# A change to a kernel

A Trainium2 kernel in raw Bass for eight cores. Each change is traced through the code before it is run; then its result is given, and at the end why.

## The inputs

From the reference program:

~~~python
D_MODEL = 1024
BATCH = 8
SEQ = 2048
DEPTH = 1
CHUNK = 64
Q_BLOCK = 128
HEAD_DIM = 64
N_HEADS_DIFF = D_MODEL // 256
DIFF_V_DIM = 2 * HEAD_DIM
N_HEADS_CHUNK = D_MODEL // 128
LEFT_CHUNKS = 8
BAND = (LEFT_CHUNKS + 1) * CHUNK
REL_CLIP = 128
N_MEM = 256
N_HEADS_MEM = 4
MEM_HEAD_DIM = D_MODEL // N_HEADS_MEM
D_FF = 4 * D_MODEL
ROPE_THETA = 10000.0
LN_EPS = 1e-5
NEG_INF = -1e30
DEEPNORM_ALPHA = (2.0 * DEPTH) ** 0.25
DEEPNORM_BETA = (8.0 * DEPTH) ** -0.25
W_DIFF_QK = N_HEADS_DIFF * 2 * HEAD_DIM
W_DIFF_V = N_HEADS_DIFF * DIFF_V_DIM
W_CHUNK = N_HEADS_CHUNK * HEAD_DIM
MIX_WIDTH = W_DIFF_V + W_CHUNK
IN_SPLITS = [W_DIFF_QK, W_DIFF_QK, W_DIFF_V, W_CHUNK, W_CHUNK, W_CHUNK]
IN_WIDTH = sum(IN_SPLITS)
def setup_inputs(seed: int = 0) -> dict:
    key = jax.random.key(seed)
    ks = jax.random.split(key, 24)
    f32 = jnp.float32
    beta = DEEPNORM_BETA
    x = jax.random.normal(ks[0], (BATCH, SEQ, D_MODEL), f32)
    mem = jax.random.normal(ks[1], (BATCH, N_MEM, D_MODEL), f32)
    start = jax.random.randint(ks[2], (BATCH, 1), 0, 64, dtype=jnp.int32) * CHUNK
    positions = (start + jnp.arange(SEQ, dtype=jnp.int32)[None, :]).astype(jnp.int32)
    col_scale = jnp.concatenate([
        jnp.ones((2 * W_DIFF_QK,), f32), jnp.full((W_DIFF_V,), beta, f32),
        jnp.ones((2 * W_CHUNK,), f32), jnp.full((W_CHUNK,), beta, f32)])
    w_in = jax.random.normal(ks[3], (DEPTH, D_MODEL, IN_WIDTH), f32) * (D_MODEL ** -0.5) * col_scale
    diff_lambda = jax.random.normal(ks[4], (DEPTH, 4, HEAD_DIM), f32) * 0.1
    subln_g = 1.0 + 0.02 * jax.random.normal(ks[5], (DEPTH, DIFF_V_DIM), f32)
    rel_bias = 0.2 * jax.random.normal(ks[6], (DEPTH, N_HEADS_CHUNK, 2 * REL_CLIP + 1), f32)
    w_o = jax.random.normal(ks[7], (DEPTH, MIX_WIDTH, D_MODEL), f32) * (MIX_WIDTH ** -0.5) * beta
    ln1_g = 1.0 + 0.02 * jax.random.normal(ks[8], (DEPTH, D_MODEL), f32)
    ln1_b = 0.02 * jax.random.normal(ks[9], (DEPTH, D_MODEL), f32)
    w_mq = jax.random.normal(ks[10], (DEPTH, D_MODEL, D_MODEL), f32) * (D_MODEL ** -0.5)
    w_mk = jax.random.normal(ks[11], (DEPTH, D_MODEL, D_MODEL), f32) * (D_MODEL ** -0.5)
    w_mv = jax.random.normal(ks[12], (DEPTH, D_MODEL, D_MODEL), f32) * (D_MODEL ** -0.5) * beta
    w_mo = jax.random.normal(ks[13], (DEPTH, D_MODEL, D_MODEL), f32) * (D_MODEL ** -0.5) * beta
    ln2_g = 1.0 + 0.02 * jax.random.normal(ks[14], (DEPTH, D_MODEL), f32)
    ln2_b = 0.02 * jax.random.normal(ks[15], (DEPTH, D_MODEL), f32)
    w_up = jax.random.normal(ks[16], (DEPTH, D_MODEL, D_FF), f32) * (D_MODEL ** -0.5) * beta
    w_down = jax.random.normal(ks[17], (DEPTH, D_FF, D_MODEL), f32) * (D_FF ** -0.5) * beta
    ln3_g = 1.0 + 0.02 * jax.random.normal(ks[18], (DEPTH, D_MODEL), f32)
    ln3_b = 0.02 * jax.random.normal(ks[19], (DEPTH, D_MODEL), f32)
    return {"x": x, "mem": mem, "positions": positions, "w_in": w_in,
            "diff_lambda": diff_lambda, "subln_g": subln_g, "rel_bias": rel_bias,
            "w_o": w_o, "ln1_g": ln1_g, "ln1_b": ln1_b,
            "w_mq": w_mq, "w_mk": w_mk, "w_mv": w_mv, "w_mo": w_mo,
            "ln2_g": ln2_g, "ln2_b": ln2_b, "w_up": w_up, "w_down": w_down,
            "ln3_g": ln3_g, "ln3_b": ln3_b}
~~~

## The kernel

This version passes the check below. Parts that the changes do not touch are left out, as marked.

~~~python
import math
from contextlib import ExitStack
import numpy as np
import ml_dtypes
import concourse.bass as bass
import concourse.mybir as mybir
from concourse.bass_utils import run_bass_kernel_spmd
F32 = mybir.dt.float32
BF16 = mybir.dt.bfloat16
I32 = mybir.dt.int32
AF = mybir.ActivationFunctionType
ALU = mybir.AluOpType
S_LEN = 2048
D = 1024
NT = 16
NG = 4
KC = 8
ALPHA = 2.0 ** 0.25
LAMBDA_INIT = 0.8 - 0.6 * math.exp(0.0)
LN_EPS = 1e-5
MASK_NEG = -1.0e4
CW1 = 6.28125
CW2 = 2.0 * math.pi - 6.28125
TWO_PI = 2.0 * math.pi
ARENA_BYTES = 210944
DIFF_UNITS = [(g, h, i) for g in range(8) for h in range(4) for i in range(g + 1)]
def chunk_kts(G):
    return list(range(max(0, 4 * G - 4), 4 * G + 4))
def chunk_geom(G, kt):
    q0 = G * 512
    return max(0, q0 - 128 * kt), min(640, q0 + 512 - 128 * kt)
def psum_plan():
    plan = {}
    used = [0] * 8
    turn = [0]
    def take(key, b=None):
        if b is None:
            b = turn[0] % 8
            turn[0] += 1
        used[b] += 1
        plan[key] = (b, used[b])
    for t in range(NT):
        take(("xtr", t))
        take(("va", t))
    for t in range(NT):
        take(("vb", t))
    for c in range(8, 16):
        for g in range(NG):
            take(("qk", c, g))
    for half in range(2):
        last = None
        for c in range(4 * half, 4 * half + 4):
            for g in range(NG):
                take(("qk", c, g))
                if last is not None:
                    take(("perm",) + last)
                last = (c, g)
        take(("perm",) + last)
    for n, (g, h, i) in enumerate(DIFF_UNITS):
        take(("ds", n), 2 * (n % 2))
        if i == g:
            take(("do", g, h), 4)
    for g in range(8):
        take(("dt", g), 6)
    n = 0
    for hp in range(4):
        for G in range(NG):
            for kt in chunk_kts(G):
                take(("cs", hp, G, kt), 2 + 2 * (n % 3))
                n += 1
            for i in range(2):
                take(("co", hp, G, i), i)
    turn[0] = 0
    def proj_ln(name):
        for j in range(2):
            for t in range(NT):
                take((name, j, t))
                if j == 1 and t >= 4:
                    take((name + "tr", t - 4))
        for t in range(NT - 4, NT):
            take((name + "tr", t))
    proj_ln("wo")
    for mt in range(2):
        take(("memtr", mt))
    for c in range(8):
        for g in range(NG):
            take(("qm", c, g))
    for c in range(8):
        take(("km", c))
    for j in range(2):
        for mt in range(2):
            take(("vm", j, mt))
    def cross_s(i):
        for mt in range(2):
            take(("xs", i, mt))
    cross_s(0)
    for i in range(16):
        if i < 15:
            cross_s(i + 1)
        take(("xz", i))
        for ec in range(2):
            take(("xo", i, ec))
    proj_ln("mo")
    def up(fg, g):
        for fc in range(4):
            take(("up", fg, fc, g))
    def down(fg, t):
        for half in range(2):
            take(("dn", fg, t, half))
    for fg in range(8):
        if fg < 7:
            for g in range(NG):
                up(fg, g)
            for t in range(NT):
                down(fg, t)
        else:
            up(fg, 0)
            for g in range(NG):
                if g + 1 < NG:
                    up(fg, g + 1)
                for t in range(4 * g, 4 * g + 4):
                    down(fg, t)
    return plan, used
def build_program():
    nc = bass.Bass("TRN2", target_bir_lowering=False)
    def din(name, shape, dt=F32):
        return nc.dram_tensor(name, list(shape), dt, kind="ExternalInput").ap()
    x_d = din("x", [S_LEN, D])
    mem_d = din("mem", [256, D])
    pos_d = din("posb", [128, S_LEN], I32)
    w_in_d = din("w_in", [D, 3072])
    w_o_d = din("w_o", [D, D])
    w_mq_d = din("w_mq", [D, D])
    w_mk_d = din("w_mk", [D, D])
    w_mv_d = din("w_mv", [D, D])
    w_mo_d = din("w_mo", [D, D])
    w_up_d = din("w_up", [D, 4096])
    w_dn_d = din("w_down", [4096, D])
    lam_d = din("lamb", [128, 256])
    subg_d = din("subg", [128, 128])
    bt_d = din("bt", [8, 128, 256])
    btc_d = din("btc", [128, 16])
    lnp_d = din("lnp", [3, 2, 128, D])
    cf_d = din("cf32", [128, 8])
    cb_d = din("cbf", [128, 256], BF16)
    out_d = nc.dram_tensor("out", [S_LEN, D], F32, kind="ExternalOutput").ap()
    plan, _ = psum_plan()
    with ExitStack() as st:
        AR = st.enter_context(nc.sbuf_tensor("arena", [128, ARENA_BYTES // 4], F32))
        PSALL = st.enter_context(nc.psum_tensor("psall", [128, 8 * 512], F32))
        PS = [PSALL[:, i * 512:(i + 1) * 512] for i in range(8)]
        def pspair(b0):
            return PSALL[:, b0 * 512:(b0 + 2) * 512].rearrange("p (t n) -> p t n", t=2)
        def sem(name):
            return st.enter_context(nc.semaphore(name))
        top = [0]
        def f32(n):
            a = (top[0] + 31) // 32 * 32
            top[0] = a + 4 * n
            assert top[0] <= ARENA_BYTES, top[0]
            return AR[:, a // 4:a // 4 + n]
        def bf16(n):
            return f32(n // 2).bitcast(BF16)
# ... lines 164 to 168 left out
        ACTT = actt_flat.rearrange("p (c t) -> p c t", c=KC)
# ... lines 170 to 179 left out
        QKT = bf16(16 * S_LEN).rearrange("p (c t) -> p c t", c=16)
        VA = bf16(NT * 4 * 130).rearrange("p (t h e) -> p t h e", t=NT, h=4)
        VB = bf16(NT * 8 * 128).rearrange("p (t h e) -> p t h e", t=NT, h=8)
# ... lines 183 to 191 left out
        BT = bt_flat.rearrange("p (h j) -> p h j", h=8)
# ... lines 193 to 207 left out
        X = f32(NT * D).rearrange("p (t n) -> p t n", t=NT)
        GB = f32(2 * D).rearrange("p (a n) -> p a n", a=2)
# ... lines 210 to 214 left out
        QMT = bf16(KC * S_LEN).rearrange("p (c t) -> p c t", c=KC)
        KMT = bf16(KC * 256).rearrange("p (c t) -> p c t", c=KC)
        MEMT = bf16(KC * 256).rearrange("p (c t) -> p c t", c=KC)
        VM = bf16(2 * D).rearrange("p (t n) -> p t n", t=2)
        MB = bf16(2 * D).rearrange("p (t n) -> p t n", t=2)
# ... lines 220 to 271 left out
        def wcols(k):
            return ring[k % 3].rearrange("p (k n) -> p k n", k=8)
        def wrows(k):
            return ring[k % 3].rearrange("p (k n) -> p k n", k=4)
        turn_of = {}
        n_turn = 80 + NT
        for key in ([("memtr", mt) for mt in range(2)] + [("qm", c, g) for c in range(8) for g in range(NG)]
                    + [("km", c) for c in range(8)] + [("vm", j, mt) for j in range(2) for mt in range(2)]):
            n_turn += 1
            turn_of[key] = "act" if n_turn % 2 else "dve"
        cross_groups = [(h, G) for h in range(4) for G in range(NG)]
        block = st.enter_context(nc.Block())
# ... lines 284 to 315 left out
        def _(e):
            def piece(k):
                if k >= 3:
                    b, u = plan[last_of[k - 3]]
                    e.wait_ge(full[b], u)
                kind, w_d, off = pieces[k]
                if kind == "c":
                    dst, src = wcols(k), w_d[:, off:off + 512]
                else:
                    dst, src = wrows(k), w_d[off:off + 512, :]
                e.dma_start(out=dst, in_=src.rearrange("(k p) n -> p k n", p=128)).then_inc(s_w[k % 3], 16)
            def beta(ln, t):
                if ln == 2 and t % 2 == 1:
                    e.wait_ge(s_nrm, 2 * NT + t + 1)
                    e.tensor_tensor(X[:, t, :], X[:, t, :], GB[:, 0, :], ALU.mult).then_inc(s_gamp, 1)
                    e.wait_ge(s_gamp, (t + 1) // 2)
                else:
                    e.wait_ge(s_gam, NT * ln + t + 1 if ln < 2 else 2 * NT + t // 2 + 1)
                if t == 0:
                    e.wait_ge(s_gb, 16 * (ln + 1))
                e.tensor_tensor(X[:, t, :], X[:, t, :], GB[:, 1, :], ALU.add).then_inc(s_aff, 1)
# ... lines 337 to 339 left out
                    e.wait_ge(full[b], u)
                e.dma_start(out=xb[t % 2], in_=x_d[t * 128:(t + 1) * 128, :]).then_inc(s_xb[t % 2], 16)
                if t == 0:
                    piece(0)
                if t == 2:
                    piece(1)
                    piece(2)
            for k in range(3, 10):
                piece(k)
            for t in range(NT):
                beta(0, t)
            e.dma_start(out=MB, in_=mem_d.rearrange("(t p) n -> p t n", p=128)).then_inc(s_mem, 16)
            for k in range(10, 18):
                piece(k)
            for t in range(NT):
                beta(1, t)
            for k in range(18, 32):
                piece(k)
            for t in range(NT):
                beta(2, t)
        @block.tensor
        def _(e):
            def bank(key):
                b, u = plan[key]
                if u > 1:
                    e.wait_ge(free[b], u - 1)
                return b
            def piece(k):
                e.wait_ge(s_w[k % 3], 16 * (k // 3 + 1))
            def gemm(key, lhs, rhs, cols, nk=KC):
                b = bank(key)
                for kc in range(nk):
                    i = e.matmul(PS[b][:, 0:cols], lhs(kc), rhs(kc), start=kc == 0, stop=kc == nk - 1)
                i.then_inc(full[b], 1)
            def feature_major(key, w, c, g):
                gemm(key, lambda kc: w[:, kc, c * 128:(c + 1) * 128],
                     lambda kc: ACTT[:, kc, g * 512:(g + 1) * 512], 512)
            def token_major(key, w, t):
                gemm(key, lambda kc: ACTT[:, kc, t * 128:(t + 1) * 128], lambda kc: w[:, kc, :], 512)
            def transposes(key, src):
                b = bank(key)
                pb = PS[b][:].bitcast(BF16)
                for c in range(KC):
                    i = e.transpose(pb[:, c * 128:(c + 1) * 128], src[:, c * 128:(c + 1) * 128], ident)
                i.then_inc(full[b], 1)
            e.wait_ge(s_cb, 16)
            for t in range(NT):
                e.wait_ge(s_xb[t % 2], 16 * (t // 2 + 1))
                transposes(("xtr", t), xb[t % 2])
                if t == 0:
                    piece(0)
                b, u = plan["xtr", t]
                e.wait_ge(free[b], u)
                token_major(("va", t), wcols(0), t)
            piece(1)
            for t in range(NT):
                token_major(("vb", t), wcols(1), t)
            for k in (2, 3):
                piece(k)
                for c in range(4):
                    for g in range(NG):
                        feature_major(("qk", 4 * k + c, g), wcols(k), c, g)
            def rotate(c, g):
                n = c * NG + g
                b2 = bank(("perm", c, g))
                e.wait_ge(s_q16, n + 1)
                e.matmul(PS[b2][:], perm, q16[n % 2], start=True, stop=True).then_inc(full[b2], 1)
            for half in range(2):
                piece(4 + half)
                for n in range(16):
                    c, g = 4 * half + n // NG, n % NG
                    feature_major(("qk", c, g), wcols(4 + half), c % 4, g)
                    if n:
                        rotate(4 * half + (n - 1) // NG, (n - 1) % NG)
                rotate(4 * half + 3, 3)
            e.wait_ge(s_rope, 32)
            e.wait_ge(s_ones, 3)
            def diff_scores(n):
                g, h, i = DIFF_UNITS[n]
                b = bank(("ds", n))
                for k in range(2):
                    kt = 2 * i + k
                    a = 128 if i == g and k == 1 else 0
                    for t in range(2):
                        rows = slice(t * 64, (t + 1) * 64)
                        m = e.matmul(PS[b + t][:, 256 * k:256 * k + 256 - a], QKT[rows, 4 + h, kt * 128:(kt + 1) * 128],
                                     QKT[rows, h, g * 256 + a:g * 256 + 256], start=True, stop=True)
                m.then_inc(full[b], 1)
            def diff_values(n):
                g, h, i = DIFF_UNITS[n]
                bo = bank(("do", g, h)) if i == 0 else 4
                b, u = plan["ds", n]
                e.wait_ge(free[b], u)
                if i == g:
                    e.wait_ge(s_msk, 4 * g + h + 1)
                for k in range(2):
                    for q in range(2):
                        if i == g and k > q:
                            continue
                        c = 256 * k + 128 * (q - k if i == g else q)
                        for t in range(2):
                            m = e.matmul(PS[bo + t][:, q * 129:(q + 1) * 129], ptp[n % 3][:, t, c:c + 128],
                                         VA[:, 2 * i + k, h, 0:129], start=i == 0 and k == 0 and q == 0, stop=False,
                                         skip_group_check=True)
                if i == g:
                    m.then_inc(full[bo], 1)
            def diff_back(g):
                b = bank(("dt", g))
                pb = PS[b][:].bitcast(BF16)
                e.wait_ge(s_y16, g + 1)
                for h in range(4):
                    for q in range(2):
                        m = e.transpose(pb[:, h * 256 + q * 128:h * 256 + q * 128 + 128], y16[g % 2][:, q, h, :], ident)
                m.then_inc(full[b], 1)
            for b in range(8):
                u = max([v[1] for k, v in plan.items() if v[0] == b and k[0] in ("qk", "perm", "vb")])
                e.wait_ge(free[b], u)
            diff_scores(0)
            for n, (g, h, i) in enumerate(DIFF_UNITS):
                if n + 1 < len(DIFF_UNITS):
                    diff_scores(n + 1)
                diff_values(n)
                if g and h == 2 and i == g:
                    diff_back(g - 1)
            diff_back(7)
            def chunk_scores(hp, G, kt):
                b = bank(("cs", hp, G, kt))
                j0, j1 = chunk_geom(G, kt)
                for i in range(2):
                    rows = slice(i * 64, i * 64 + 64)
                    m = e.matmul(PS[b + i][:, 0:j1 - j0], QKT[rows, 12 + hp, kt * 128:(kt + 1) * 128],
                                 QKT[rows, 8 + hp, 128 * kt + j0:128 * kt + j1], start=True, stop=True)
                m.then_inc(full[b], 1)
            def chunk_values(hp, G, kt, n, first, last):
                b, u = plan["cs", hp, G, kt]
                j0, j1 = chunk_geom(G, kt)
                c0 = 128 * kt + j0 - G * 512
                if first:
                    for i in range(2):
                        bank(("co", hp, G, i))
                e.wait_ge(free[b], u)
                for i in range(2):
                    h = 2 * hp + i
                    m = e.matmul(PS[i][:, c0:c0 + j1 - j0], VB[:, kt, h, :],
                                 ptp[n % 3][:, i, 0:j1 - j0], start=first, stop=False, skip_group_check=True)
                    if last:
                        m.then_inc(full[i], 1)
            for key in (("ds", 142), ("ds", 143), ("do", 7, 3), ("dt", 7)):
                b, u = plan[key]
                e.wait_ge(free[b], u)
            n = 0
            for hp in range(4):
                for G in range(NG):
                    kts = chunk_kts(G)
                    for kt in kts[:2]:
                        chunk_scores(hp, G, kt)
                    for i, kt in enumerate(kts):
                        if i + 2 < len(kts):
                            chunk_scores(hp, G, kts[i + 2])
                        chunk_values(hp, G, kt, n, i == 0, i == len(kts) - 1)
                        n += 1
            def proj_ln(name, k0):
                ln = ("wo", "mo").index(name)
                def back(t):
                    e.wait_ge(s_cast, NT * ln + t + 1)
                    transposes((name + "tr", t), xs16[t % 2])
                for j in range(2):
                    piece(k0 + j)
                    for t in range(NT):
                        token_major((name, j, t), wcols(k0 + j), t)
                        if j == 1 and t >= 4:
                            back(t - 4)
                for t in range(NT - 4, NT):
                    back(t)
            b, u = plan["co", 3, 3, 1]
            e.wait_ge(free[0], plan["co", 3, 3, 0][1])
            e.wait_ge(free[b], u)
            for b in range(2, 8, 2):
                u = max(v[1] for k, v in plan.items() if v[0] == b and k[0] in ("cs", "ds", "do", "dt"))
                e.wait_ge(free[b], u)
            proj_ln("wo", 6)
            e.wait_ge(s_mem, 16)
            for mt in range(2):
                transposes(("memtr", mt), MB[:, mt, :])
            for t in range(NT):
                b, u = plan["wotr", t]
                e.wait_ge(free[b], u)
            for j in range(2):
                piece(8 + j)
                for c in range(4):
                    for g in range(NG):
                        feature_major(("qm", 4 * j + c, g), wcols(8 + j), c, g)
            for mt in range(2):
                b, u = plan["memtr", mt]
                e.wait_ge(free[b], u)
            for j in range(2):
                w = wcols(10 + j)
                piece(10 + j)
                for c in range(4):
                    gemm(("km", 4 * j + c), lambda kc: w[:, kc, c * 128:(c + 1) * 128],
                         lambda kc: MEMT[:, kc, :], 256)
            for j in range(2):
                w = wcols(12 + j)
                piece(12 + j)
                for mt in range(2):
                    gemm(("vm", j, mt), lambda kc: MEMT[:, kc, mt * 128:(mt + 1) * 128],
                         lambda kc: w[:, kc, :], 512)
            for c in range(8):
                b, u = plan["qm", c, 3]
                e.wait_ge(free[b], u)
                b, u = plan["km", c]
                e.wait_ge(free[b], u)
            for j in range(2):
                for mt in range(2):
                    b, u = plan["vm", j, mt]
                    e.wait_ge(free[b], u)
            def cross_scores(i):
                h, G = cross_groups[i]
                for mt in range(2):
                    gemm(("xs", i, mt), lambda dc: KMT[:, 2 * h + dc, mt * 128:(mt + 1) * 128],
                         lambda dc: QMT[:, 2 * h + dc, G * 512:(G + 1) * 512], 512, 2)
            def cross_values(i):
                h, G = cross_groups[i]
                for mt in range(2):
                    b, u = plan["xs", i, mt]
                    e.wait_ge(free[b], u)
                gemm(("xz", i), lambda mt: ones_bf, lambda mt: ptm[(2 * i + mt) % 4], 512, 2)
                for ec in range(2):
                    gemm(("xo", i, ec), lambda mt: VM[:, mt, h * 256 + ec * 128:h * 256 + (ec + 1) * 128],
                         lambda mt: ptm[(2 * i + mt) % 4], 512, 2)
            cross_scores(0)
            for i in range(16):
                if i < 15:
                    cross_scores(i + 1)
                cross_values(i)
            for i in range(16):
                for ec in range(2):
                    b, u = plan["xo", i, ec]
# ... lines 578 to 582 left out
            def up(fg, g):
                for fc in range(4):
                    feature_major(("up", fg, fc, g), wcols(16 + 2 * fg), fc, g)
            def down(fg, t):
                e.wait_ge(s_sq, 16 * fg + 4 * (t // 4) + 4)
                w = wrows(17 + 2 * fg)
                for half in range(2):
                    gemm(("dn", fg, t, half), lambda fc: hts[fg % 2][:, fc, t * 128:(t + 1) * 128],
                         lambda fc: w[:, fc, half * 512:(half + 1) * 512], 512, 4)
            for fg in range(8):
                piece(16 + 2 * fg)
                if fg < 7:
# ... lines 595 to 597 left out
                    for t in range(NT):
                        down(fg, t)
                else:
                    up(fg, 0)
                    piece(17 + 2 * fg)
# ... lines 603 to 608 left out
        def _(e):
            order = [0]
            def step(i):
                i.then_inc(s_ac, 1)
                order[0] += 1
            def from_bank(key):
                b, u = plan[key]
                e.wait_ge(full[b], u)
                return b
            def evac(key, dst, src=lambda b: PS[b][:]):
                b = from_bank(key)
                e.copy(dst, src(b)).then_inc(free[b], 1)
            def evac_t(key, dst):
                b = from_bank(key)
                e.copy(dst, PS[b][:].bitcast(BF16).rearrange("p (c t) -> p c t", c=KC)).then_inc(free[b], 1)
            for t in range(NT):
# ... lines 625 to 642 left out
            def diff_exp(n):
                g, h, i = DIFF_UNITS[n]
                b = from_bank(("ds", n))
                w = 384 if i == g else 512
                e.activation(ptp[n % 3][:, :, 0:w], pspair(b)[:, :, 0:w], AF.Exp, scale=0.125).then_inc(free[b], 1)
            def diff_rstd(g):
                e.wait_ge(s_ss, g + 1)
                step(e.activation(rsd[g % 2], ssd[g % 2], AF.Ln, scale=1.0 / 128.0, bias=epsc))
                e.wait_ge(s_ac, order[0])
                e.activation(rsd[g % 2], rsd[g % 2], AF.Exp, scale=-0.5).then_inc(s_rs, 1)
            e.wait_ge(s_cf, 16)
            for n, (g, h, i) in enumerate(DIFF_UNITS):
                if g and h == 1 and i == 0:
                    diff_rstd(g - 1)
                diff_exp(n)
            diff_rstd(7)
            b, u = plan["dt", 7]
            e.wait_ge(free[b], u)
            n = 0
            nb = 0
            g = 0
            for hp in range(4):
                for G in range(NG):
                    for kt in chunk_kts(G):
# ... lines 667 to 669 left out
                        if j0 < 256:
                            nb += 1
                            e.wait_ge(s_bias, nb)
                        i = e.activation(ptp[n % 3][:, :, 0:w_plain], pspair(b)[:, :, 0:w_plain], AF.Exp, scale=0.125)
                        if w_plain < w_all:
                            i = e.activation(ptp[n % 3][:, :, w_plain:w_all], pspair(b)[:, :, w_plain:w_all], AF.Exp,
                                             scale=0.125, bias=maskb2)
                        i.then_inc(free[b], 1)
# ... lines 678 to 685 left out
            def ln_scale(ln, t):
                k = t % 3 if ln == 0 else (NT * ln + t) % 3
                mv = stats_t[:, k * 20 + 12:k * 20 + 14]
                rstd = stats_t[:, k * 20 + 14:k * 20 + 15]
# ... lines 690 to 699 left out
            def ln_cast(ln, t):
                e.wait_ge(s_aff, NT * ln + t + 1)
                if t >= 2:
                    b, u = plan[("wotr", "motr")[ln], t - 2]
                    e.wait_ge(full[b], u)
                e.copy(xs16[t % 2], X[:, t, :]).then_inc(s_cast, 1)
            def ln_back(ln, t):
                evac_t((("wotr", "motr")[ln], t), ACTT[:, :, t * 128:(t + 1) * 128])
            def norm(ln):
                for t in range(NT + 4):
                    if t >= 4:
                        ln_back(ln, t - 4)
                    if 3 <= t < NT + 3:
                        ln_cast(ln, t - 3)
                    if 1 <= t < NT + 1:
                        ln_scale(ln, t - 1)
            norm(0)
            def shared(key, dst, cols=512):
                if turn_of[key] == "act":
                    evac(key, dst, lambda b: PS[b][:, 0:cols])
            for mt in range(2):
                if turn_of["memtr", mt] == "act":
# ... lines 722 to 730 left out
            def cross_exp(i):
                for mt in range(2):
                    b = from_bank(("xs", i, mt))
                    if i >= 2:
                        bo, u = plan["xo", i - 2, 1]
                        e.wait_ge(full[bo], u)
                    e.activation(ptm[(2 * i + mt) % 4], PS[b][:], AF.Exp, scale=1.0 / 16.0).then_inc(free[b], 1)
            cross_exp(0)
            for i in range(16):
# ... lines 740 to 742 left out
                if i >= 2:
                    bo, u = plan["xo", i - 2, 1]
                    e.wait_ge(free[bo], u)
                e.activation(rzm[i % 2], PS[b][:], AF.Ln).then_inc(free[b], 1)
                e.wait_ge(free[b], plan["xz", i][1])
# ... lines 748 to 750 left out
            def relu(fg, g, n):
                for fc in range(4):
                    b = from_bank(("up", fg, fc, g))
                    if n >= 3:
                        e.wait_ge(s_sq, n - 2)
                    e.activation(rl[n % 3], PS[b][:], AF.Relu).then_inc(free[b], 1)
                    n += 1
                return n
            for fg in range(8):
                if fg < 7:
                    for g in range(NG):
                        n = relu(fg, g, n)
                else:
                    n = relu(fg, 0, n)
                    for g in range(NG):
# ... lines 766 to 771 left out
        @block.vector
        def _(e):
            order = [0]
            def step(i):
                i.then_inc(s_dv, 1)
                order[0] += 1
            def ordered():
                e.wait_ge(s_dv, order[0])
            def from_bank(key):
                b, u = plan[key]
                e.wait_ge(full[b], u)
                return b
            e.memset(ones_bf, 1.0).then_inc(s_ones, 1)
            e.memset(VA[:, :, :, 128:129], 1.0).then_inc(s_ones, 1)
            e.memset(VB[:, :, :, 64:128], 1.0).then_inc(s_ones, 1)
            pf, kf, ki = scr[0], scr[2], scr[3].bitcast(I32)
            e.wait_ge(s_cf, 16)
            for g in range(NG):
                cs = slice(g * 512, (g + 1) * 512)
                e.wait_ge(s_pos, 16 * (g + 1))
                if g:
                    e.wait_ge(s_tab, g)
                e.tensor_copy(pf, posi).then_inc(s_posu, 1)
                e.wait_ge(s_posu, g + 1)
                step(e.tensor_scalar(kf, pf, invf_lo, None, ALU.mult))
                ordered()
                step(e.scalar_tensor_tensor(pf, pf, invf, kf, ALU.mult, ALU.add))
                for which, tab in ((0, sin_t), (1, cos_t)):
                    ang = tab[:, cs]
                    ordered()
                    step(e.tensor_scalar(ang, pf, 0.0 if which == 0 else math.pi / 2, None, ALU.add))
                    ordered()
                    step(e.tensor_scalar(kf, ang, 1.0 / TWO_PI, None, ALU.mult))
                    ordered()
                    step(e.tensor_copy(ki, kf))
                    ordered()
                    step(e.tensor_copy(kf, ki))
                    ordered()
                    step(e.scalar_tensor_tensor(ang, kf, -CW1, ang, ALU.mult, ALU.add))
                    ordered()
                    step(e.scalar_tensor_tensor(ang, kf, -CW2, ang, ALU.mult, ALU.add))
                    ordered()
                    step(e.tensor_scalar(kf, ang, math.pi, -TWO_PI, ALU.is_gt, ALU.mult))
                    ordered()
                    step(e.tensor_tensor(ang, ang, kf, ALU.add))
                    ordered()
                    step(e.tensor_scalar(kf, ang, -math.pi, TWO_PI, ALU.is_lt, ALU.mult))
                    ordered()
                    i = e.tensor_tensor(ang, ang, kf, ALU.add)
                    if which == 0:
                        step(i)
                    else:
                        i.then_inc(s_tab, 1)
            e.wait_ge(s_sin, 2)
            step(e.tensor_scalar(sin_t, sin_t, sgn, None, ALU.mult))
            ordered()
            for n in range(32):
                c, g = n // NG, n % NG
                cs = slice(g * 512, (g + 1) * 512)
                b = from_bank(("qk", c, g))
                if n:
                    e.wait_ge(s_rope, n)
                else:
                    e.wait_ge(s_tab, NG)
                e.wait_ge(s_q16, n + 1)
                e.tensor_tensor(scr[0], PS[b][:], cos_t[:, cs], ALU.mult).then_inc(free[b], 1)
                b2 = from_bank(("perm", c, g))
                e.tensor_tensor(scr[1], PS[b2][:], sin_t[:, cs], ALU.mult).then_inc(free[b2], 1)
                e.wait_ge(free[b2], plan["perm", c, g][1])
                e.tensor_tensor(QKT[:, c, cs], scr[0], scr[1], ALU.add).then_inc(s_rope, 1)
            e.wait_ge(s_btin, 16)
            e.wait_ge(s_btcin, 16)
            for h in range(8):
                step(e.tensor_scalar(BT[:, h, :], BT[:, h, :], btc_all[:, h:h + 1], None, ALU.subtract))
            ordered()
            e.tensor_scalar(bt_flat, bt_flat, 8.0, None, ALU.mult).then_inc(s_bt, 1)
            e.wait_ge(s_lamin, 16)
            lp2 = lp.rearrange("p (a d) -> p a d", a=2)
            l4 = lamt.rearrange("p (a d) -> p a d", a=4)
            neglam, e1, e2 = smallf[:, 0:1], smallf[:, 1:2], smallf[:, 2:3]
            step(e.tensor_tensor(lp2[:, 0, :], l4[:, 0, :], l4[:, 1, :], ALU.mult))
            step(e.tensor_tensor(lp2[:, 1, :], l4[:, 2, :], l4[:, 3, :], ALU.mult))
            ordered()
            e.reduce_sum(e1, lp2[:, 0, :], mybir.AxisListType.X).then_inc(s_le, 1)
            e.reduce_sum(e2, lp2[:, 1, :], mybir.AxisListType.X).then_inc(s_le, 1)
            e.wait_ge(s_lx, 2)
            step(e.scalar_tensor_tensor(neglam, e2, -LAMBDA_INIT, e1, ALU.add, ALU.subtract))
            e.wait_ge(s_gin, 16)
            step(e.tensor_scalar(gbc, gbc, 1.0 - LAMBDA_INIT, None, ALU.mult))
            ordered()
            ov = pspair(4)
            rz = rzd[:, 0:4].rearrange("p (t q) -> p t q", t=2)
            rzn = rzd[:, 4:6]
            def diff_mask(n):
                b, u = plan["ds", n]
                e.wait_ge(free[b], u)
                p32 = ptp[n % 3][64:128, :, :].bitcast(F32).rearrange("p t (k n) -> p t k n", k=2)
                e.memset(p32[:, :, :, 0:32], 0.0).then_inc(s_msk, 1)
            def diff_combine(g, h):
                b = from_bank(("do", g, h))
                y = yb[g % 2]
                ordered()
                step(e.reciprocal(rz, ov[:, :, 0:258].rearrange("p t (q e) -> p t q e", q=2)[:, :, :, 128]))
                ordered()
                step(e.tensor_scalar(rzn, rz[:, 1, :], neglam, None, ALU.mult))
                for q in range(2):
                    step(e.tensor_scalar(y[:, q, h, :], ov[:, 0, q * 129:q * 129 + 128], rz[:, 0, q:q + 1], None, ALU.mult))
                ordered()
                for q in range(2):
                    m = e.scalar_tensor_tensor(y[:, q, h, :], ov[:, 1, q * 129:q * 129 + 128], rzn[:, q:q + 1],
                                               y[:, q, h, :], ALU.mult, ALU.add)
                    if q == 0:
                        step(m)
                m.then_inc(free[b], 1)
            def diff_sums(g):
                b, u = plan["do", g, 3]
                e.wait_ge(free[b], u)
                yf = yb[g % 2].rearrange("p q h e -> p (q h e)")
                step(e.tensor_tensor(ysq, yf, yf, ALU.mult))
                ordered()
                e.reduce_sum(ssd[g % 2], ysq.rearrange("p (x e) -> p x e", x=8), mybir.AxisListType.X).then_inc(s_ss, 1)
            def diff_norm(g):
                e.wait_ge(s_rs, g + 1)
                if g >= 2:
                    b, u = plan["dt", g - 2]
                    e.wait_ge(full[b], u)
                for q in range(2):
                    for h in range(4):
                        m = e.scalar_tensor_tensor(y16[g % 2][:, q, h, :], yb[g % 2][:, q, h, :],
                                                   rsd[g % 2][:, 4 * q + h:4 * q + h + 1], gbc, ALU.mult, ALU.mult)
                        if q + h < 4:
                            step(m)
                m.then_inc(s_y16, 1)
                e.wait_ge(s_y16, g + 1)
            def diff_place(g):
                b = from_bank(("dt", g))
                e.tensor_copy(ACTT[:, 0:4, g * 256:(g + 1) * 256],
                              PS[b][:].bitcast(BF16).rearrange("p (h t) -> p h t", h=4)).then_inc(free[b], 1)
            for n, (g, h, i) in enumerate(DIFF_UNITS):
                if i < g:
                    continue
                diff_mask(n)
                diff_combine(g, h)
                if g and h == 1:
                    diff_norm(g - 1)
                if h == 3:
                    if g:
                        diff_place(g - 1)
                    diff_sums(g)
            diff_norm(7)
            diff_place(7)
            e.wait_ge(s_bt, 1)
            g = 0
            for hp in range(4):
                for G in range(NG):
                    for kt in chunk_kts(G):
                        j0, j1 = chunk_geom(G, kt)
                        wa = max(0, min(j1, 256) - j0)
                        if wa:
                            b = from_bank(("cs", hp, G, kt))
                            pp = pspair(b)[:, :, 0:wa]
                            e.tensor_tensor(pp, pp, BT[:, 2 * hp:2 * hp + 2, j0:j0 + wa], ALU.add).then_inc(s_bias, 1)
                    for i in range(2):
                        rows = slice(i * 64, i * 64 + 64)
                        from_bank(("co", hp, G, i))
                        e.wait_ge(s_crz, 2 * g + i + 1)
                        e.tensor_tensor(ACTT[rows, 4 + hp, G * 512:(G + 1) * 512], PS[i][0:64, :],
                                        fs[2 * (g % 2) + i][0:64, :], ALU.mult).then_inc(free[i], 1)
                    g += 1
            def ln_stats(ln, t):
                k = t % 3 if ln == 0 else (NT * ln + t) % 3
                st6 = stats_t[:, k * 20:k * 20 + 12].rearrange("p (a b) -> p a b", a=2)
                mv = stats_t[:, k * 20 + 12:k * 20 + 14]
                negmean = stats_t[:, k * 20 + 15:k * 20 + 16]
                if NT * ln + t >= 3:
                    e.wait_ge(s_nrm, NT * ln + t - 2)
                step(e.bn_stats(st6[:, 0, :], X[:, t, 0:512]))
                step(e.bn_stats(st6[:, 1, :], X[:, t, 512:1024]))
                ordered()
                step(e.bn_aggr(mv, st6))
                ordered()
                e.tensor_scalar(negmean, mv[:, 0:1], -1.0, None, ALU.mult).then_inc(s_mv, 1)
            def ln_gamma(ln, t):
                e.wait_ge(s_nrm, NT * ln + t + 1)
                if t == 0:
                    e.wait_ge(s_gb, 16 * (ln + 1))
                e.tensor_tensor(X[:, t, :], X[:, t, :], GB[:, 0, :], ALU.mult).then_inc(s_gam, 1)
            def proj_ln(ln, name):
                for j in range(2):
                    for t in range(NT):
                        n = j * NT + t
                        b = from_bank((name, j, t))
                        dst = X[:, t, j * 512:(j + 1) * 512]
                        if ln == 0:
                            e.wait_ge(s_xin[n % 3], 16 * (n // 3 + 1))
                            e.scalar_tensor_tensor(dst, xin[n % 3], ALPHA, PS[b][:], ALU.mult, ALU.add).then_inc(free[b], 1)
                        else:
                            e.scalar_tensor_tensor(dst, dst, ALPHA, PS[b][:], ALU.mult, ALU.add).then_inc(free[b], 1)
                        if j == 1:
                            e.wait_ge(free[b], plan[name, 1, t][1])
                            ln_stats(ln, t)
                            if t >= 2:
                                ln_gamma(ln, t - 2)
                for t in (NT - 2, NT - 1):
                    ln_gamma(ln, t)
            proj_ln(0, "wo")
            def shared(key, dst, cols=512):
                if turn_of[key] == "dve":
                    b = from_bank(key)
                    e.tensor_copy(dst, PS[b][:, 0:cols]).then_inc(free[b], 1)
            for mt in range(2):
                if turn_of["memtr", mt] == "dve":
                    b = from_bank(("memtr", mt))
                    e.tensor_copy(MEMT[:, :, mt * 128:(mt + 1) * 128],
                                  PS[b][:].bitcast(BF16).rearrange("p (c t) -> p c t", c=KC)).then_inc(free[b], 1)
            for c in range(8):
                for g in range(NG):
                    shared(("qm", c, g), QMT[:, c, g * 512:(g + 1) * 512])
            for c in range(8):
                shared(("km", c), KMT[:, c, :], 256)
            for j in range(2):
                for mt in range(2):
                    shared(("vm", j, mt), VM[:, mt, j * 512:(j + 1) * 512])
            for i, (h, G) in enumerate(cross_groups):
                e.wait_ge(s_rzm, i + 1)
                for ec in range(2):
                    b = from_bank(("xo", i, ec))
                    e.tensor_tensor(ACTT[:, 2 * h + ec, G * 512:(G + 1) * 512], PS[b][:], rzm[i % 2],
                                    ALU.mult).then_inc(free[b], 1)
            proj_ln(1, "mo")
            def square(fg, g, n):
                for fc in range(4):
                    b, u = plan["up", fg, fc, g]
                    e.wait_ge(free[b], u)
                    if n >= 32 and g == 0 and fc == 0:
                        b, u = plan["dn", fg - 2, 15, 1]
                        e.wait_ge(full[b], u)
                    e.tensor_tensor(hts[fg % 2][:, fc, g * 512:(g + 1) * 512], rl[n % 3], rl[n % 3],
                                    ALU.mult).then_inc(s_sq, 1)
                    n += 1
                return n
            def accumulate(fg, t):
                for half in range(2):
                    b = from_bank(("dn", fg, t, half))
                    dst = X[:, t, half * 512:(half + 1) * 512]
                    if fg == 0:
                        if half == 0:
                            e.wait_ge(s_aff, NT + t + 1)
                        e.scalar_tensor_tensor(dst, dst, ALPHA, PS[b][:], ALU.mult, ALU.add).then_inc(free[b], 1)
                    else:
                        bp, u = plan["dn", fg - 1, t, half]
                        e.wait_ge(free[bp], u)
                        e.tensor_tensor(dst, dst, PS[b][:], ALU.add).then_inc(free[b], 1)
            def ln_gamma_even(t):
                if t % 2 == 0:
                    e.wait_ge(s_nrm, 2 * NT + t + 1)
                    e.wait_ge(s_gb, 48)
                    e.tensor_tensor(X[:, t, :], X[:, t, :], GB[:, 0, :], ALU.mult).then_inc(s_gam, 1)
            n = 0
            for fg in range(8):
                if fg < 7:
                    for g in range(NG):
                        n = square(fg, g, n)
                    for t in range(NT):
                        accumulate(fg, t)
                else:
                    n = square(fg, 0, n)
                    for g in range(NG):
# ... lines 1040 to 1106 left out
_CACHE = {}
def kernel(**inputs):
    in_maps = _prep(**inputs)
    if "nc" not in _CACHE:
        _CACHE["nc"] = build_program()
    res = run_bass_kernel_spmd(_CACHE["nc"], in_maps, core_ids=list(range(8)))
    return np.stack([r["out"] for r in res.results], axis=0).astype(np.float32)
~~~

## The check

Each version is built for the chip and then run in the instruction-level simulator with its race detector on. The run must end, and the outputs must be finite and agree with the reference within bounds. A version can fail by a data race, a semaphore race, a deadlock, NaN or inf, wrong values, a read of memory that it has not written, or a refusal by the build. The simulator fills memory that was never written with NaN and refuses most reads of bytes that still belong to an earlier tile.

## Change 1, to the kernel above

~~~diff
--- before.py
+++ after.py
@@ -59,9 +59,10 @@
     for n, (g, h, i) in enumerate(DIFF_UNITS):
         take(("ds", n), 2 * (n % 2))
         if i == g:
-            take(("do", g, h), 4)
-    for g in range(8):
-        take(("dt", g), 6)
+            take(("do", g, h), 4 + 2 * (h % 2))
+            if g and h == 2:
+                take(("dt", g - 1), 6)
+    take(("dt", 7), 6)
     n = 0
     for hp in range(4):
         for G in range(NG):
@@ -484,7 +485,7 @@
                                  ptp[n % 3][:, i, 0:j1 - j0], start=first, stop=False, skip_group_check=True)
                     if last:
                         m.then_inc(full[i], 1)
-            for key in (("ds", 142), ("ds", 143), ("do", 7, 3), ("dt", 7)):
+            for key in (("ds", 142), ("ds", 143), ("do", 7, 2), ("do", 7, 3), ("dt", 7)):
                 b, u = plan[key]
                 e.wait_ge(free[b], u)
             n = 0
@@ -859,7 +860,7 @@
             e.wait_ge(s_gin, 16)
             step(e.tensor_scalar(gbc, gbc, 1.0 - LAMBDA_INIT, None, ALU.mult))
             ordered()
-            ov = pspair(4)
+            ov2 = [pspair(4), pspair(6)]
             rz = rzd[:, 0:4].rearrange("p (t q) -> p t q", t=2)
             rzn = rzd[:, 4:6]
             def diff_mask(n):
@@ -869,6 +870,7 @@
                 e.memset(p32[:, :, :, 0:32], 0.0).then_inc(s_msk, 1)
             def diff_combine(g, h):
                 b = from_bank(("do", g, h))
+                ov = ov2[h % 2]
                 y = yb[g % 2]
                 ordered()
                 step(e.reciprocal(rz, ov[:, :, 0:258].rearrange("p t (q e) -> p t q e", q=2)[:, :, :, 128]))
@@ -910,13 +912,13 @@
             for n, (g, h, i) in enumerate(DIFF_UNITS):
                 if i < g:
                     continue
+                if g and h == 3:
+                    diff_place(g - 1)
                 diff_mask(n)
                 diff_combine(g, h)
                 if g and h == 1:
                     diff_norm(g - 1)
                 if h == 3:
-                    if g:
-                        diff_place(g - 1)
                     diff_sums(g)
             diff_norm(7)
             diff_place(7)
~~~

### Trace

1. The hunks in order.
- Plan: `take(("do", g, h), 4 + 2 * (h % 2))` moves odd-head value outputs from bank 4 (pair 4, 5) to bank 6 (pair 6, 7). `("dt", g - 1)` stays on bank 6 but is numbered after `do(g, 2)`, and `dt(7)` comes last.
- Tensor engine before the chunk phase: the list of awaited keys gains `("do", 7, 2)`.
- Vector engine: `ov` becomes `ov2 = [pspair(4), pspair(6)]`, picked by `ov2[h % 2]` in `diff_combine`.
- Vector loop: `diff_place(g - 1)` moves from after `diff_combine(g, 3)` to before `diff_mask` at `h == 3`.
- No hunk touches `diff_values` on the tensor engine.

2. Plan numbers. Let A be the use count of bank 4 before the phase and B that of bank 6. For g = 0: do(0,0) = (4, A+1), do(0,1) = (6, B+1), do(0,2) = (4, A+2), do(0,3) = (6, B+2). For g = 1: do(1,0) = (4, A+3), do(1,1) = (6, B+3), do(1,2) = (4, A+4), dt(0) = (6, B+4), do(1,3) = (6, B+5). The tensor engine issues `diff_back(g - 1)` at `g and h == 2 and i == g`, after `diff_values(n)`, so the dt position in the plan agrees with its issue order.

3. First trips, g = 0, n = 0 to 3. Each unit has i = 0 = g. The line is `bo = bank(("do", g, h)) if i == 0 else 4`, so `bo` comes from the plan: 4, 6, 4, 6. `m.then_inc(full[bo], 1)` raises full[4] to A+1, full[6] to B+1, full[4] to A+2, full[6] to B+2. The loop before `diff_scores(0)` waits for every bank's earlier uses to be freed, so bank 7, now written as `PS[bo + 1]`, is clear too. `diff_combine(0, 1)` waits full[6] ≥ B+1 and reads `pspair(6)`, which is what was written. The whole of g = 0 agrees.

4. Is the shared `rz`/`rzn` scratch at risk now that successive combines use different banks? The last `scalar_tensor_tensor` of one combine raises only `free[b]`, not `s_dv`, and reads `rzn[:, 1:2]`. The next combine rewrites `rzn` only after `ordered()` has seen its own reciprocal complete, and that reciprocal follows the old reader on the same queue. The Trainium skill's page on VectorE says the next op does not start until the pipe empties, though it warns that this is no visibility fence for a read after a write. Here the reader comes before that reciprocal on the queue and `ordered()` has seen the reciprocal complete, so the reader's bytes are already consumed. That closes it.

5. Middle trip, g = 1, h = 1: units n = 6 (i = 0) and n = 7 (i = 1). At n = 6 `bank(("do", 1, 1))` gives 6 after free[6] ≥ B+2, which `diff_combine(0, 3)` supplies. The matmuls write banks 6 and 7; `i == g` is false, so nothing is raised. At n = 7, i = 1, so the expression takes `else 4`. The matmuls go to `PS[4]` and `PS[5]`, and, since `i == g`, `m.then_inc(full[bo], 1)` raises full[4] to A+4. full[6] stays at B+2. The fixed 4 was right when every do key lived on bank 4; it is not for odd h with g ≥ 1.

6. Does the stray write at n = 7 race with `diff_combine(1, 0)` reading banks 4 and 5? Before it, the tensor engine waits `s_msk` ≥ 4·1 + 1 + 1 = 6. The sixth increment is the memset of `diff_mask(7)`, queued on the vector engine after `diff_combine(1, 0)` in full. VectorE's queue is strict FIFO with a drain between ops, so the combine's PSUM reads precede that memset's completion. No overlap follows on the printed lines, though this ordering is indirect.

7. What does the vector engine do next? After `diff_mask(7)` it enters `diff_combine(1, 1)`, whose `from_bank(("do", 1, 1))` is `e.wait_ge(full[6], B+3)`. With full[6] = B+2 it blocks. The only remaining source is the tensor engine's next increment of full[6].

8. Tensor engine after n = 7: unit n = 8 is (1, 2, 0). `bank(("do", 1, 2))` waits free[4] ≥ A+3, given by `diff_combine(1, 0)`, so it passes. Unit n = 9 is (1, 2, 1), with `i == g`, so it waits `s_msk` ≥ 4 + 2 + 1 = 7. The seventh increment belongs to `diff_mask(9)`, queued behind the blocked `diff_combine(1, 1)`. The increment of full[6] that could help, in `diff_back(0)`, comes only after `diff_values(9)`. It would raise full[6] to B+3, but it is never reached.

9. Can another engine break this? `full` in this phase is raised only by tensor-engine instructions, and `s_msk` only by `diff_mask`. The scalar engine can finish `diff_rstd(0)`, since `diff_sums(0)` ran in g = 0, and can exponentiate the scores already issued; it then waits for more. The wait cycle is tensor on `s_msk` = 7, vector on full[6] = B+3. It holds on every schedule.

10. The remaining hunks. The moved `diff_place(g - 1)` would need full[6] for dt, raised after the h = 2 units, before the tensor engine's do(g, 3) waits free[6]; the new place before `diff_mask` supplies that in time. The added `("do", 7, 2)` wait is satisfiable by its combine in a run that got that far. `pspair(6)` covers columns 3072 to 4095 of `PSALL`, in bounds, and each VectorE instruction on it has one tensor input from PSUM. These are sound but not reached.

11. Weighing. A finite wrong answer would need the vector engine to pass `diff_combine(1, 1)`, which it cannot. Stray accumulation in bank 4 is real but never read. The possible overlap of step 6 is closed by `s_msk`. The certain fault is the stall at g = 1, h = 1, caused by `else 4` in `diff_values`; the run is expected to stop there as a deadlock.

Verdict before the run: it deadlocks (chance of passing: 2 in 100).

### Result

The version deadlocked.

~~~text
DeadlockException: Deadlock detected!
simulate(): machine quiescent with 5 timeline(s) still parked — deadlock:
  Core 0: PE waits for DVE, DVE waits for PE.
  Core 0: PE is stuck at I-1671 (EventSemaphore, just before kernel.py:442): diff_masked (Sem139) is 6 and must be >= 7. DVE I-11327 (Memset, kernel.py:870) would add 1, but comes 21 instructions after I-11306, where DVE is stuck; 25 more instructions would add to it.
  Core 0: DVE is stuck at I-11306 (EventSemaphore, just before kernel.py:876): full6 (Sem106) is 20 and must be >= 21. PE I-1687 (Matmult, kernel.py:453) would add 1, but comes 16 instructions after I-1671, where PE is stuck; 119 more instructions would add to it.
  Core 0: SP is stuck at I-60 (EventSemaphore, just before kernel.py:299): full1 (Sem101) is 18 and must be >= 34. PE I-3659 (Matmult, kernel.py:484) would add 1, but comes 1988 instructions after I-1671, where PE is stuck; 91 more instructions would add to it.
  Core 0: ACT is stuck at I-8857 (EventSemaphore, just before kernel.py:648): full2 (Sem102) is 23 and must be >= 24. PE I-1692 (Matmult, kernel.py:426) would add 1, but comes 21 instructions after I-1671, where PE is stuck; 180 more instructions would add to it.
  Core 0: PL is stuck at I-224 (EventSemaphore, just before kernel.py:327): full7 (Sem107) is 18 and must be >= 20. PE I-4415 (Matmult, kernel.py:373) would add 1, but comes 2744 instructions after I-1671, where PE is stuck; 74 more instructions would add to it.
~~~

## Trying a fix

Steps 5, 7 and 8 found this: the message's DVE wait, full6 at 20 needing 21, is do(1, 1), whose raise went to full[4] through `else 4`; PE's diff_masked 6 of 7 is step 8. The bank must come from the plan for every i.

~~~diff
--- before.py
+++ after.py
@@ -429,5 +429,5 @@
             def diff_values(n):
                 g, h, i = DIFF_UNITS[n]
-                bo = bank(("do", g, h)) if i == 0 else 4
+                bo = bank(("do", g, h)) if i == 0 else plan["do", g, h][0]
                 b, u = plan["ds", n]
                 e.wait_ge(free[b], u)
~~~

Every unit of a head now accumulates and signals on one pair. Bank 6 is used as do(g, 1), dt(g - 1), do(g, 3), matching the plan. `diff_sums` now waits only on free[6], yet that last combine follows the h = 2 combine on the same queue; `rope` and `y16` already lean on such completion order. `diff_place` frees the transpose before do(g, 3), so no new cycle shows. Left-out lines and a race hidden by the stall are the small risks. Chance of passing: 92 in 100.

The patched version passed the check.

The run confirms that the simulator accepts the full set of hunks with this line; no hunk was tested alone, and the patched version was not run on a chip. The patch cures the fault, adds no wait and gives up no part of the change. The try's "`rope` and `y16` already lean on such completion order" holds for `y16`, where a single raise by the last of eight instructions stands for them all, and for `rope`, where the wait on `free[b2]`, raised by the write of `scr[1]`, stands for the earlier write of `scr[0]` too. Each of the 32 `rope` writes of `QKT` on the vector engine raises `s_rope` itself, and the tensor engine waits for 32. The printed lines show no second place to mend.

## Why change 1 failed

The rule, from the code, is that the matmul's address, the semaphore its last matmul raises and the consumer's wait must name the same bank on every trip. Before the change the literal in `else 4` was protected because every `do` key was on bank 4. A chip would hang as well: these are real semaphore waits, and the debugging page lists unsatisfiable waits as a cause of hangs (not run).

The trace in hindsight. The trace reached the real cause, and steps 5, 7 and 8 decide it.

One closing claim is false: step 10 calls its hunks "not reached", but `pspair(6)` is read by `diff_combine(0, 1)` and `diff_combine(0, 3)` in g = 0, as step 3 says; only the moved `diff_place` and the added `("do", 7, 2)` wait are not reached. Step 8's "could help" is loose: `diff_back(0)` itself first waits for `free[6]` at B+3, which only the stuck `diff_combine(1, 1)` would raise.

Step 9 says no other engine helps, partly over left-out lines; the quiescent state settles that for this run. The patched version keeps step 4's scratch reuse and step 10's moved `diff_place`, so its pass settles both for the simulator only. Step 6's stray write is gone in the patched version.

To carry over. When a plan moves some keys to another PSUM bank, check every place that names the old bank as a literal, especially loop trips after the first, for both the matmul address and the semaphore that its last matmul raises.
